# A change to a kernel

A Trainium2 kernel in raw Bass. Each change is traced through the code before it is run; then its result is given, and at the end why.

## The inputs

From the reference program:

~~~python
D_MODEL = 1024
BATCH = 1
SEQ = 512
DEPTH = 1
CHUNK = 64
Q_BLOCK = 128
ROPE_THETA = 500000.0
EPS = 1e-6
NEG = -1e30
MLA_HEADS = 8
MLA_Q_LORA = 384
MLA_KV_LORA = 256
MLA_NOPE = 64
MLA_ROPE = 32
MLA_V = 64
DSA_HEADS = 8
DSA_HEAD_DIM = 64
DSA_ROT = DSA_HEAD_DIM // 4
IDX_HEADS = 8
IDX_DIM = 64
IDX_ROT = IDX_DIM // 4
DSA_TOPK_MAX = 256
N_GROUPS = 8
EXPERTS_PER_GROUP = 4
N_EXPERTS = N_GROUPS * EXPERTS_PER_GROUP
EXPERT_FF = 256
TOPK_IN_GROUP = 2
IN_SIZES = (
    MLA_Q_LORA,
    MLA_KV_LORA,
    MLA_ROPE,
    DSA_HEADS * DSA_HEAD_DIM,
    DSA_HEADS * DSA_HEAD_DIM,
    DSA_HEADS * DSA_HEAD_DIM,
    IDX_HEADS * IDX_DIM,
    IDX_DIM,
    IDX_HEADS,
    D_MODEL,
    D_MODEL,
)
IN_WIDTH = sum(IN_SIZES)
DEPTH_2 = 2
HEAD_DIM = 128
ROT_DIM = HEAD_DIM // 4
DIL_PAIRS = ((128, 1), (512, 4), (2048, 16))
N_GROUPS_2 = len(DIL_PAIRS)
A_HEADS = D_MODEL // HEAD_DIM
A_WIDTH = A_HEADS * HEAD_DIM
A_QKV = N_GROUPS_2 * A_WIDTH
B_KEY = 128
B_VAL = 128
def setup_inputs(seed=0):
    out = dict(first_inputs(seed))
    for name, value in second_inputs(seed + 1).items():
        if name != "x":
            out[name + "_2"] = value
    return out
def setup_inputs(seed=0):
    import zlib
    import numpy as np
    out = dict(_drawn_inputs(seed))
    spreads = {}
    factors = {'mla_q_norm_g': 3.529,
     'mla_kv_norm_g': 2.89,
     'b_router_group': 4.009,
     'b_router_expert': 4.466,
     'q_gain_a_2': 8.0,
     'k_gain_a_2': 8.0,
     'mem_norm_gain_2': 8.0,
     'mem_q_gain_2': 8.0,
     'mem_k_gain_2': 8.0,
     'o_gain_b_2': 8.0}
    for name, (base, spread) in spreads.items():
        noise = np.random.default_rng([zlib.crc32(name.encode()), seed]).standard_normal(out[name].shape)
        drawn = base * np.exp(spread * noise) if base else spread * noise
        out[name] = __import__('jax').numpy.asarray(drawn.astype(out[name].dtype))
    for name, factor in factors.items():
        out[name] = (out[name] * factor).astype(out[name].dtype)
    return out
~~~

## The kernel

This version passes the check below. Parts that the changes do not touch are left out, as marked.

~~~python
from contextlib import ExitStack
import numpy as np
import concourse.bass as bass
from concourse import mybir
F32 = mybir.dt.float32
F32R = mybir.dt.float32r
I32 = mybir.dt.int32
ALU = mybir.AluOpType
ACT = mybir.ActivationFunctionType
AX = mybir.AxisListType
P = 128
T, D = 512, 1024
NT, KD = T // P, D // P
EPS = 1e-6
NEG = -1e30
LOW = -3e38
GONE = -3.4e38
THETA = 500000.0
RAW, SPL = 6, 4
PIECE = 1024
H8 = 8
TOPK = min(256, T // 4)
NGRP, EPG, FF = 8, 4, 256
# ... lines 24 to 75 left out
def build(nc, A, out):
    ctx = ExitStack()
    with ctx:
        def sb(name, shape, dt=F32):
            return ctx.enter_context(nc.sbuf_tensor(name, shape, dt))
        sems = {}
        def S(name):
            if name not in sems:
                sems[name] = ctx.enter_context(nc.semaphore(name))
            return sems[name]
# ... lines 86 to 97 left out
        arena = sb("arena", [P, n_arena])
        pb = ctx.enter_context(nc.psum_tensor("pb", [P, 8, 512], F32))
        ACC = [pb[:, i, :] for i in range(4)]
        TP = [pb[:, 4 + i, :] for i in range(2)]
        SC = [pb[:, 6 + i, :] for i in range(2)]
# ... lines 103 to 141 left out
        chunks = []
        CH = {}
        def chunk(name, srcs, n, at, k, per, nt=NT, mem=False, order=None):
            first = len(pieces)
# ... lines 146 to 223 left out
        TPU, ntp = {}, [0]
# ... lines 225 to 248 left out
            tpu(f"fl{hh}", 4)
        for c in range(3):
            tpu(f"y1{c}", 4)
        AU, nau = {}, 0
# ... lines 253 to 258 stand in the diff
        piece_used = S("piece_used")
        acc_ready = S("acc_ready")
        acc_free = [S(f"acc_free{t}") for t in range(NT)]
        tp_ready = S("tp_ready")
# ... lines 263 to 269 stand in the diff
        top[0] = phase0 + 4096
        qk_tok = take(3072, NT, H8, 96)
        qaT = take(4096, H8, T)
        kaT = take(4096, H8, T)
        v_a = take(2048, NT, 512)
# ... lines 275 to 287 left out
        y_pos = a0 + 8480 + 4096 + 2048 + 512
        y1 = view(y_pos, 4096, NT, D)
        gb = [view(a0 + 12576, 2048, NT, 512),
              view(a0 + 8480, 2048, NT, 512)]
# ... lines 292 to 298 stand in the diff
        kidup = work2[:, 2048:2560].rearrange("p (t c) -> p t c", t=NT)
        ropetmp2 = work2[:, 0:3072]
        wi_s = stat(32).rearrange("p (t h) -> p t h", t=NT)
        max8 = stat(8)
        def norm_cols(n):
# ... lines 304 to 313 left out
        att_mx, att_nm, att_l, att_rl = stat(12), stat(4), stat(4), stat(4)
        w_slot = lambda buf, p, i: buf[:, i, 0:slot_cols(p)]
        def mla_unit(i):
            h, qt = i // NT, i % NT
            kw = P * (qt + 1)
            return dict(q=qaT[0:96, h, qt * P:qt * P + P], k=kaT[0:96, h, 0:kw], mask=cmask[:, 512 - kw:512], scale=96 ** -0.5,
# ... lines 320 to 326 stand in the diff
            return dict(q=qkbT[r0:r0 + 64, h // 2, qt * P:qt * P + P], k=qkbT[r0:r0 + 64, 4 + h // 2, 0:kw], mask=mask, scale=0.125,
                        kw=kw, v=[qkvb[:, b, 1024 + 64 * h:1088 + 64 * h] for b in range(qt + 1)],
                        dv=64, o=o_tokb[:, qt, 64 * h:64 * h + 64], sb=s_sb2, pt=pt2)
        top[0] = a0 + 4096
        c_moe = take(C_MOE - C_BASE)
        before, iota_g, iota_s, iota_p = (const(k, c_moe, C_BASE) for k in ("before", "iota_g", "iota_s", "iota_p"))
# ... lines 333 to 446 left out
        def mem_unit(i):
            h, qt = i // NT, i % NT
            return dict(q=qmT[:, h, qt * P:qt * P + P], k=kmT[:, h, :], mask=None, scale=HD ** -0.5, kw=MEM,
                        v=[vm[:, b, P * h:P * h + P] for b in range(2)], dv=P,
                        o=mix[:, qt, 1024 + P * h:1152 + P * h], sb=ms_sb, pt=mpt)
        def dil_unit(hd, r):
# ... lines 453 to 455 left out
            return dict(s=[(DS[0], q(0), kT[:, b, 0, :], wmask[:, (3 - r) * P:(7 - r) * P], sc(0)),
# ... lines 457 to 459 left out
                        o=mix[:, r, P * hd:P * hd + P], U=AU["dil"] + NT * hd + r)
        DS = [SC[0], SC[1][:, 0:P], SC[1][:, P:2 * P]]
        D_OUT = SC[1][:, 2 * P:3 * P]
        def attention_step(i):
            return ("scores", "probs", "output")[i % 3], i // 3
        AHEAD = 3
        LOOK = 3
# ... lines 467 to 472 stand in the diff
            return ACC[u % 4][:, 0:n]
        block = ctx.enter_context(nc.Block())
        @block.sync
        def _(sp):
# ... lines 477 to 512 left out
        def wait_acc(eng, j, t):
            c = chunks[j]
            if t == c["nt"] - 1:
                eng.wait_ge(piece_used, c["first"] + c["count"])
            else:
                eng.wait_ge(acc_ready, readies[j] + t + 1)
        def wait_tp_read(eng, name, n):
            for par in range(2):
                last = max(u for u in range(TPU[name], TPU[name] + n) if u % 2 == par) if n > 1 or TPU[name] % 2 == par else None
                if last is not None:
                    eng.wait_ge(tp_free[par], last // 2 + 1)
        def wait_used(eng, name):
            eng.wait_ge(piece_used, chunks[CH[name]]["first"] + chunks[CH[name]]["count"])
        def wait_read(eng, name, t):
            eng.wait_ge(acc_free[t], bank_uses[CH[name]][t] + 1)
# ... lines 528 to 535 left out
            def link(ins):
                chain[0] += 1
                ins.then_inc(S("pool_step"), 1)
                pool.wait_ge(S("pool_step"), chain[0])
# ... lines 540 to 662 left out
        def _(act):
            his = [0]
            def feed(p):
                if p >= NP:
                    return
                act.wait_ge(raw_in[p % RAW], 96 * (p // RAW + 1))
                if p >= SPL:
                    act.wait_ge(piece_used, p - SPL + 1)
                act.activation(w_slot(whi, p, p % SPL), w_slot(wraw, p, p % RAW), ACT.Copy).then_inc(hi_done, 1)
# ... lines 672 to 674 left out
            def after(j):
                feed(chunks[j]["first"] + chunks[j]["count"] - 1 + SPL)
            def evac(name, dst, func=ACT.Copy, scale=1.0):
                j = CH[name]
                during(j)
                for t in range(chunks[j]["nt"]):
                    wait_acc(act, j, t)
                    src = ACC[t][:, 0:chunks[j]["n"]]
                    d = dst(t)
                    if len(d.shape) == 3:
                        src = src.rearrange("p (h c) -> p h c", h=d.shape[1])
                    act.activation(d, src, func, scale=scale).then_inc(acc_free[t], 1)
                after(j)
            def hi(name, i, dst, src, gain=None):
                act.wait_ge(tp_ready, TPU[name] + i + 1)
                act.activation(dst, src, ACT.Copy, scale=1.0 if gain is None else gain).then_inc(act_hi, 1)
            def tcopy(name, i, dst, src, scale=1.0):
                u = TPU[name] + i
                act.wait_ge(tp_ready, u + 1)
                act.activation(dst, src, ACT.Copy, scale=scale).then_inc(tp_free[u % 2], 1)
            def tb(name, i):
                return TP[(TPU[name] + i) % 2]
            def sumsq(src, junk, ss, name, t):
                if t:
                    act.wait_ge(norm_ss, so_far(name, 1, t))
                act.activation(junk, src, ACT.Square, accum_out=ss).then_inc(norm_ss, 1)
# ... lines 701 to 703 left out
            def attention(name, unit, n):
                U0 = AU[name]
                def out_of_psum(i):
                    u = unit(i)
                    U = U0 + i
                    act.wait_ge(att_o, U + 1)
                    act.wait_ge(att_r, U + 1)
                    act.activation(u["o"], SC[U % 2][:, 0:u["dv"]], ACT.Copy, scale=att_rl[:, U % 4:U % 4 + 1]
                                   ).then_inc(att_done, 1)
                def exponentials(i):
                    u = unit(i)
                    U = U0 + i
                    act.wait_ge(att_m, U + 1)
                    s = u["sb"][U % len(u["sb"])][:, 0:u["kw"]]
                    masked = u["mask"] is not None
                    act.activation(s, s if masked else scores_out(U, u["kw"]), ACT.Exp, bias=att_nm[:, U % 4:U % 4 + 1],
                                   scale=1.0 if masked else u["scale"],
                                   accum_out=att_l[:, U % 4:U % 4 + 1]).then_inc(att_p, 1)
                for i in range(n + 2):
                    if i < n:
# ... lines 724 to 729 stand in the diff
                        act.wait_ge(head_red, so_far(name, 3, t))
                    wait_read(act, chunk, t)
                    act.activation(sq, tok[:, t, :], ACT.Square).then_inc(head_sq, 1)
                root(name, dst)
# ... lines 734 to 763 left out
            def gate_out(l, c, tmp):
                j = CH[f"gate{l}{THIRDS[l][c]}"]
                for t in range(NT):
                    n = NT * c + t
                    wait_acc(act, j, t)
                    if l == 1 and c < 2:
                        act.activation(ACC[t], ACC[t], ACT.Silu).then_inc(S("silu_in"), 1)
# ... lines 771 to 773 left out
                    act.activation(tmp[n % len(tmp)], ACC[t][:, :], ACT.Silu).then_inc(acc_free[t], 1)
# ... lines 775 to 796 left out
            for name, c0, w in (("cq", 0, 384), ("ckv", 384, 256)):
                for t in range(NT):
                    act.wait_ge(acc_free[t], 2)
# ... lines 800 to 814 left out
            attention("mla", mla_unit, 32)
# ... lines 816 to 818 left out
            for name, tok, c0 in (("idx0", idx, 0), ("idx1", idx, 292), ("qkvb0", qkvb, 0), ("qkvb1", qkvb, 512),
                                  ("qkvb2", qkvb, 1024)):
                evac(name, lambda t: tok[:, t, c0:c0 + chunks[CH[name]]["n"]])
# ... lines 822 to 824 left out
            for i in range(8):
                tcopy("qkb", i, qkbT[:, i, :], tb("qkb", i))
            for n in range(24):
                kw = P * (n // 8 + 2)
                act.wait_ge(S("idx_mm"), n + 1)
# ... lines 830 to 843 stand in the diff
            for i in range(2):
                during(CH[f"ob{i}"])
                after(CH[f"ob{i}"])
            wait_used(act, "gb1")
            for k in range(KD):
                hi("y", k, AT_hi[:, k, :], tb("y", k))
            for i in range(2):
                during(CH[f"out{i}"])
                after(CH[f"out{i}"])
# ... lines 853 to 858 left out
            for t in range(NT):
                act.wait_ge(norm_xs, so_far("ffn", 2, t + 1))
                act.activation(xs_hi[:, t, :], bigt[:, t, :], ACT.Copy).then_inc(S("xs_hi"), 1)
            act.wait_ge(S("rt_exp"), 1)
            act.activation(r_e, r_d, ACT.Exp).then_inc(S("rt_exp_done"), 1)
            memory_squares(0, gen_sil.rearrange("p a b -> p (a b)"))
            act.wait_ge(S("rt_exp"), 2)
            act.activation(r_e2, r_d2, ACT.Exp).then_inc(S("rt_exp_done"), 1)
            act.wait_ge(S("key_mm"), 1)
            act.activation(keyrow, ACC[2], ACT.Copy).then_inc(S("key_row"), 1)
            act.wait_ge(S("rt_comb"), 1)
            act.activation(comb_s[:, :, 0:4], comb4, ACT.Copy).then_inc(S("comb_hi"), 1)
            memory_root(0)
            def feed_in(g, j):
# ... lines 873 to 877 left out
                act.activation(whi[:, p % SPL, :], wraw[:, p % RAW, :], ACT.Copy).then_inc(hi_done, 1)
# ... lines 879 to 881 left out
            def gathered(g, i):
                act.wait_ge(tp_ready, g * 2 + (TPU["moe"] + i + 1))
                for k in range(4):
                    r = act.activation(xg_hi[:, 4 * i + k, :], TP[i][:, k * P:k * P + P], ACT.Copy,
                                       scale=g_ffn[:, 4 * i + k:4 * i + k + 1])
                r.then_inc(act_hi, 1)
            def silu(g, e):
                act.wait_ge(piece_used, g * PPG + (P_MOE + piece_of["gu", e, 3] + 1))
                act.wait_ge(S("hid_done"), g * EPG + (e + 1))
                act.activation(sg_sb[e % 2], ACC[e % 2][:, 0:FF], ACT.Silu).then_inc(S("silu"), 1)
            def hidden_hi(g, e):
                act.wait_ge(S("hd_t"), g * EPG + (e + 1))
                act.activation(hd_hi[e % 2], SC[e % 2][:, 0:FF], ACT.Copy).then_inc(S("hd_hi"), 1)
# ... lines 895 to 898 left out
            def group(g, last):
# ... lines 900 to 916 left out
                for n in range(2):
                    act.activation(y_hi[:, 512 * n:512 * n + 512], ACC[2 + n], ACT.Copy).then_inc(S("y_hi"), 1)
# ... lines 919 to 946 left out
            for hd in range(9):
                for i in range(12):
                    step, r = attention_step(i)
                    if hd:
                        u = dil_unit(hd - 1, r)
                        U = u["U"]
# ... lines 953 to 1068 left out
        def _(dve):
            chain, los = [0], [0]
            def link(ins):
                chain[0] += 1
                ins.then_inc(S("dve_step"), 1)
                dve.wait_ge(S("dve_step"), chain[0])
            def feed(p):
                if p >= NP or lo_by_pool(p):
                    return
                dve.wait_ge(hi_done, p + 1)
                dve.tensor_tensor(w_slot(wlo, p, p % SPL), w_slot(wraw, p, p % RAW), w_slot(whi, p, p % SPL).bitcast(F32),
                                  ALU.subtract).then_inc(lo_done[p % SPL], 1)
# ... lines 1081 to 1083 left out
            def after(j):
                feed(chunks[j]["first"] + chunks[j]["count"] - 1 + SPL)
            def flow(name):
                during(CH[name])
                after(CH[name])
            def lo(name, i, dst, src, hi, gain=None):
# ... lines 1090 to 1096 left out
                r.then_inc(tp_free[u % 2], 1)
# ... lines 1098 to 1122 left out
            def attention(name, unit, n):
                U0 = AU[name]
                def maxima(i):
                    u, U = unit(i), U0 + i
                    r, kw = U % 4, u["kw"]
                    nm, mx = att_nm[:, r:r + 1], att_mx[:, 3 * r:3 * r + 1]
                    dve.wait_ge(att_s, U + 1)
                    if u["mask"] is None:
                        link(dve.tensor_reduce(mx, scores_out(U, kw), AX.X, ALU.max))
                        dve.tensor_scalar(nm, mx, -u["scale"], None, ALU.mult).then_inc(att_m, 1)
                    else:
                        link(dve.tensor_tensor_reduce(u["sb"][U % len(u["sb"])][:, 0:kw], scores_out(U, kw), u["mask"], u["scale"],
                                                      LOW, ALU.add, ALU.max, mx))
                        dve.tensor_scalar(nm, mx, -1.0, None, ALU.mult).then_inc(att_m, 1)
                for i in range(LOOK):
                    maxima(i)
                for i in range(n):
                    u, U = unit(i), U0 + i
                    if i + LOOK < n:
                        maxima(i + LOOK)
                    pt = u["pt"][i % len(u["pt"])]
                    if i >= len(u["pt"]):
                        dve.wait_ge(att_o, U - len(u["pt"]) + 1)
                    tu = TPU[name] + i
                    dve.wait_ge(tp_ready, tu + 1)
# ... lines 1148 to 1153 stand in the diff
                for t in range(NT):
                    wait_acc(dve, j, t)
                    d = dst(t)
                    dve.tensor_tensor(d, ACC[t][:, :], d, ALU.add).then_inc(acc_free[t], 1)
                after(j)
# ... lines 1159 to 1163 left out
            def memory_stage(l, rows, scaled, place):
                name = f"n{l + 2}"
                row_norm(name, NT, D, rows, dst=scaled)
                flow(f"mkv{l}0")
# ... lines 1168 to 1170 left out
                head_norm(f"km{l}", km_tok, 2, mg[l][:, P:2 * P], msq)
                flow(f"qm{l}")
                head_norm(f"qm{l}", qm_tok, NT, mg[l][:, 0:P], msq)
                flow(f"mkv{l}1")
                attention(f"mat{l}", mem_unit, 16)
# ... lines 1176 to 1182 stand in the diff
                        dve.wait_ge(S("silu_in"), NT * c + t + 1)
                        dve.tensor_tensor(m, m, ACC[t], ALU.mult).then_inc(acc_free[t], 1)
                        continue
                    wait_read(dve, f"gate{l}{i}", t)
                    dve.tensor_tensor(m, m, tmp[(NT * c + t) % len(tmp)], ALU.mult).then_inc(S(f"gated{l}"), 1)
# ... lines 1188 to 1226 left out
            for name in ("idx0", "idx1", "qkvb0", "qkvb1", "qkvb2"):
                flow(name)
            dve.wait_ge(S("b_rot"), 2)
            dve.wait_ge(tp_ready, TPU["ki"] + 1)
            for n in range(24):
                qt, h = 1 + n // 8, n % 8
                kw = P * (qt + 1)
                sc, w = score[:, qt - 1, 0:kw], wi_s[:, qt, h:h + 1]
                dve.wait_ge(S("idx_relu"), n + 1)
                if h == 0:
                    dve.tensor_scalar(sc, rel[n % 2][:, 0:kw], w, None, ALU.mult).then_inc(S("idx_add"), 1)
                else:
                    dve.wait_ge(S("idx_add"), n)
                    dve.scalar_tensor_tensor(sc, rel[n % 2][:, 0:kw], w, sc, ALU.mult, ALU.add).then_inc(S("idx_add"), 1)
# ... lines 1241 to 1246 stand in the diff
                    qt, r = 1 + n // ROUNDS, n % ROUNDS
                    kw = P * (qt + 1)
                    sc, left = score[:, qt - 1, 0:kw], tk[:, 0:kw]
                    src = left if r else sc
                    link(dve.max(max8, src))
                    link(dve.match_replace(left, max8, src, GONE))
# ... lines 1253 to 1263 stand in the diff
                            wait_read(dve, "g" + name[1:], t)
# ... lines 1265 to 1275 stand in the diff
                j = CH[f"ob{i}"]
                during(j)
# ... lines 1278 to 1283 stand in the diff
                    y = y1[:, t, 512 * i:512 * i + 512]
                    wait_read(dve, f"ob{i}", t)
                    dve.tensor_tensor(y, y, gb[i][:, t, :], ALU.add).then_inc(S("y_sum"), 1)
                after(j)
            for k in range(KD):
# ... lines 1289 to 1297 left out
            link(dve.tensor_tensor(lg, ACC[0][:, 0:NT * 40].rearrange("p (t c) -> p t c", t=NT), rows(b_rt, 40), ALU.add))
# ... lines 1299 to 1483 left out
            for hd in range(9):
                for i in range(12):
                    step, r = attention_step(i)
                    if hd:
                        u = dil_unit(hd - 1, r)
                        U = u["U"]
# ... lines 1490 to 1578 left out
            for hh in range(2):
# ... lines 1580 to 1584 left out
                for i in range(4):
                    H = 4 * hh + i
# ... lines 1587 to 1618 left out
                def collect(m):
# ... lines 1620 to 1627 left out
                    elif i <= 7:
                        half = 1 << i - 1
                        mask = halves(lmask[:, i - 1, :], half)[1].bitcast(I32).unsqueeze(1).broadcast_to([P, NT, 64 // half, half])
# ... lines 1631 to 1639 left out
                first, end = 36 * hh, 36 * hh + 36
# ... lines 1641 to 1647 left out
                for n in range(first, end):
# ... lines 1649 to 1652 left out
                    H = n // 9
# ... lines 1654 to 1675 left out
        def _(pe):
            PASSES = lambda ah, al, bh, bl: ((ah, bh), (ah, bl), (al, bh))
            def project_piece(name, i):
                for t in range(chunks[CH[name]]["nt"]):
                    project_tile(name, i, t)
            def project_tile(name, i, t):
                j = CH[name]
                c = chunks[j]
                n, per, nt = c["n"], c["per"], c["nt"]
                p = c["first"] + i
                if t == 0:
                    pe.wait_ge(lo_done[p % SPL], p // SPL + 1)
                if i == 0 and bank_uses[j][t]:
                    pe.wait_ge(acc_free[t], bank_uses[j][t])
                for kk in range(per):
                    kc = i * per + kk
                    cols = slice(t * P, t * P + P)
                    ah, al = ((AT_mem_hi[:, kc, cols], AT_mem_lo[:, kc, cols]) if c["mem"] else
                              (AT_hi[:, (c["at"] + kc) % 12, cols], AT_lo[:, (c["at"] + kc) % 12, cols]))
                    bh, bl = (w[:, p % SPL, kk * n:kk * n + n] for w in (whi, wlo))
                    for q, (a, b) in enumerate(PASSES(ah, al, bh, bl)):
                        mm = pe.matmul(ACC[t][:, 0:n], a, b, start=kc == 0 and q == 0,
                                       stop=i == c["count"] - 1 and kk == per - 1 and q == 2)
                if t == nt - 1:
                    mm.then_inc(piece_used, 1)
                elif i == c["count"] - 1:
                    mm.then_inc(acc_ready, 1)
            def project(name, operand=None):
                c = chunks[CH[name]]
                if isinstance(operand, str):
                    operand = range(TPU[operand], TPU[operand] + c["count"] * c["per"])
                for i in range(c["count"]):
                    if operand is not None:
                        for u in operand[i * c["per"]:(i + 1) * c["per"]]:
                            pe.wait_ge(tp_free[u % 2], u // 2 + 1)
                    project_piece(name, i)
            def transposes(name, i, blocks):
                u = TPU[name] + i
                if u >= 2:
                    pe.wait_ge(tp_free[u % 2], u // 2)
                at = 0
                for b in blocks:
                    tr = pe.transpose(TP[u % 2][0:b.shape[1], at:at + P], b, ident)
                    at += P
                tr.then_inc(tp_ready, 1)
# ... lines 1721 to 1725 left out
            def attention(name, unit, n):
                U0 = AU[name]
                def scores(i):
                    u, U = unit(i), U0 + i
                    pe.matmul(scores_out(U, u["kw"]), u["q"], u["k"], start=True, stop=True).then_inc(att_s, 1)
                def probs_t(i):
                    u, U = unit(i), U0 + i
                    pe.wait_ge(att_p, U + 1)
                    s = u["sb"][U % len(u["sb"])]
                    transposes(name, i, [s[:, P * b:P * b + P] for b in range(u["kw"] // P)])
                def output(i):
                    u, U = unit(i), U0 + i
# ... lines 1738 to 1744 stand in the diff
                    mm.then_inc(att_o, 1)
                for i in range(LOOK):
                    scores(i)
                for i in range(n + 1):
# ... lines 1749 to 1754 stand in the diff
            def read_all(name):
                for t in range(chunks[CH[name]]["nt"]):
                    wait_read(pe, name, t)
            def memory_t(l):
                rows_t(f"mem{l}", KD, lambda t: memx[l][:, t, :], nt=2)
            def memory_stage(l, rows):
                project(f"mkv{l}0", f"mem{l}")
                rows_t(f"n{l + 2}", KD, rows)
                project(f"qm{l}", f"n{l + 2}")
                for name, tok, nt in ((f"km{l}", km_tok, 2), (f"qm{l}", qm_tok, NT)):
                    if tok is qm_tok:
                        project(f"mkv{l}1")
# ... lines 1767 to 1799 left out
            wait_tp_read(pe, "ka", H8)
# ... lines 1801 to 1804 left out
            pe.wait_ge(att_done, AU["mla"] + 32)
# ... lines 1806 to 1822 left out
            for n in range(24):
                qt, h = 1 + n // 8, n % 8
                r0 = 64 * (h % 2)
                kw = P * (qt + 1)
                if n >= 2:
# ... lines 1828 to 1840 stand in the diff
            project("ob1")
            pe.wait_ge(S("y_sum"), 2 * NT)
            for k in range(KD):
                transposes("y", k, [y1[:, t, P * k:P * k + P] for t in range(NT)])
            project("out0", "y")
            project("out1")
# ... lines 1847 to 1851 left out
            read_all("out1")
            for t in range(NT):
                for k in range(KD):
                    mm = pe.matmul(ACC[0][:, 40 * t:40 * t + 40], h2T[:, k, t * P:t * P + P], w_rt[:, k, :],
                                   start=k == 0, stop=k == KD - 1)
            mm.then_inc(S("rt_mm"), 1)
            pe.wait_ge(S("rt_oneh"), 1)
            for t in range(NT):
                for b in range(t + 1):
                    mm = pe.matmul(ACC[1][:, 8 * t:8 * t + 8], before if b == t else ones, oneh[:, b, :],
                                   start=b == 0, stop=b == t)
            mm.then_inc(S("rank_mm"), 1)
            pe.wait_ge(S("rt_over"), 1)
            pe.matmul(ACC[1][:, 64:64 + NT], ones, r_over, start=True, stop=True).then_inc(S("over_mm"), 1)
            pe.wait_ge(S("key_b"), 1)
            for t in range(NT):
                mm = pe.matmul(ACC[2][:, t * P:t * P + P], keyb[:, t, :], ident, start=True, stop=True)
            mm.then_inc(S("key_mm"), 1)
# ... lines 1870 to 1875 left out
            def gather(g, i):
                pe.wait_ge(tp_free[i], g + (TPU["moe"] // 2))
                for k in range(4):
                    n = 0
                    cols = slice((4 * i + k) * P, (4 * i + k) * P + P)
                    for part in (xs_hi, xs_lo):
                        for t in range(NT):
                            mm = pe.matmul(TP[i][:, k * P:k * P + P], part[:, t, cols], pick[:, t, :], start=n == 0, stop=n == 7)
                            n += 1
                mm.then_inc(tp_ready, 1)
            def slot_weights(g):
                for t in range(NT):
                    mm = pe.matmul(ACC[1][:, 0:2 * EPG], pick[:, t, :], comb_s[:, t, :], start=t == 0, stop=t == NT - 1)
                mm.then_inc(S("ws_mm"), 1)
            def gate_up(g, e, qs):
                for q in qs:
# ... lines 1892 to 1896 left out
                    if e == 0 and q % 2 == 0:
                        pe.wait_ge(tp_free[q // 2], g + (TPU["moe"] // 2 + 1))
                    for kk in range(2):
                        k = 2 * q + kk
                        bh, bl = (w[:, s, kk * 512:kk * 512 + 512] for w in (whi, wlo))
                        for n, (a, b) in enumerate(PASSES(xg_hi[:, k, :], xg_lo[:, k, :], bh, bl)):
                            mm = pe.matmul(ACC[e % 2], a, b, start=k == 0 and n == 0, stop=k == 7 and n == 2)
                    mm.then_inc(piece_used, 1)
# ... lines 1905 to 1911 left out
            def down(g, e):
                for b in range(2):
# ... lines 1914 to 1916 left out
                    for n in range(2):
# ... lines 1918 to 1920 left out
                        for q, (x, y) in enumerate(PASSES(hd_hi[e % 2][:, b * P:b * P + P], hd_lo[e % 2][:, b * P:b * P + P], bh, bl)):
                            mm = pe.matmul(ACC[2 + n], x, y, start=e == 0 and b == 0 and q == 0, stop=e == 3 and b == 1 and q == 2)
                    mm.then_inc(piece_used, 1)
            def scatter(g, tiles):
                for i in tiles:
# ... lines 1926 to 1931 left out
                    for q, y in enumerate((y_hi, y_lo)):
                        mm = pe.matmul(SC[i % 2], put[:, t * P:t * P + P], y[:, 512 * n:512 * n + 512], start=q == 0, stop=q == 1)
                    mm.then_inc(S("sc_ready"), 1)
# ... lines 1935 to 1971 left out
            with pe.If(pe.value_load(flag[0:1, 0:1], min_val=0, max_val=T) > 0):
                with pe.Fori(0, NGRP * EPG) as e:
                    pe.wait_ge(S("gen_in"), e * 48 + 48)
                    for f in range(2):
                        for w in range(2):
                            for k in range(KD):
                                mm = pe.matmul(ACC[2 * w + f], gen_gu[:, w, k, f * P:f * P + P], h2T[:, k, :],
                                               start=k == 0, stop=k == KD - 1)
                    mm.then_inc(S("gen_gu"), 1)
                    pe.wait_ge(S("gen_hid"), e + 2)
                    for i in range(2 * NT):
                        t, n = i // 2, i % 2
                        pe.wait_ge(S("gen_add"), e * 8 + (i + 1))
                        for f in range(2):
                            mm = pe.matmul(SC[i % 2], gen_hid[:, f, t * P:t * P + P], gen_d[:, f, 512 * n:512 * n + 512],
                                           start=f == 0, stop=f == 1)
                        mm.then_inc(S("gen_y"), 1)
# ... lines 1989 to 1992 left out
            for hd in range(9):
                for i in range(12):
                    step, r = attention_step(i)
                    if hd:
                        u = dil_unit(hd - 1, r)
                        U, name = u["U"], f"da{r}_{hd - 1}"
                        if step == "scores":
                            if r == 0:
# ... lines 2001 to 2007 stand in the diff
                        elif step == "probs":
                            pe.wait_ge(att_p, U + 1)
                            transposes(name, 0, [d_s[:, P * b:P * b + P] for b in range(4)])
                            transposes(name, 1, [d_s[:, P * b:P * b + P] for b in (4, 5)])
                        else:
                            wait_tp_read(pe, name, 2)
                            for b, v in enumerate(u["v"]):
                                mm = pe.matmul(D_OUT, d_pt[:, P * b:P * b + P], v, start=b == 0, stop=b == 5)
                            mm.then_inc(att_o, 1)
                    if hd == 8:
                        project_piece(f"gate0{THIRDS[0][i // 4]}", i % 4)
# ... lines 2019 to 2021 left out
                    project_piece(f"{'qkv'[i // 4]}d{hd}", i % 4)
# ... lines 2023 to 2036 left out
            for hh in range(2):
# ... lines 2038 to 2053 left out
                for h in range(4):
                    H = 4 * hh + h
                    for i in range(10):
# ... lines 2057 to 2075 left out
                        for c0, s, rhs in blocks:
# ... lines 2077 to 2079 left out
                            mm = pe.matmul(dst, tile(k, s), rhs, start=True, stop=True)
                        mm.then_inc(S("gl_mm"), 1)
# ... lines 2082 to 2086 left out
                    for t in range(NT):
                        for s in range(t + 1):
                            mm = pe.matmul(TP[H % 2][:, t * P:t * P + P], lA[:, s, t * P:t * P + P], lv[:, s, P * h:P * h + P],
                                           start=s == 0, stop=s == t)
                    mm.then_inc(S("gl_o"), 1)
# ... lines 2092 to 2124 left out
~~~

## The check

Each version is built for the chip and then run in the instruction-level simulator with its race detector on. The run must end, and the outputs must be finite and agree with the reference within bounds. A version can fail by a data race, a semaphore race, a deadlock, NaN or inf, wrong values, a read of memory that it has not written, or a refusal by the build. The simulator fills memory that was never written with NaN and refuses most reads of bytes that still belong to an earlier tile. The race detector takes semaphore waits and drains, with what follows from them, as order. Queue order serves between TensorE's matmuls and transposes, except in the row-tile case below; on another engine it does not order a compute instruction's write after an earlier compute instruction's read, whatever the distance. It also counts as data races, when nothing orders them, two engines on one PSUM bank and 32-partition quadrant, reads included; two matmuls from different row tiles of one tiling mode into one bank and quadrant; and two Pool instructions in which different Q7 cores both read or both write the same 16 partitions, the cores being counted from each operand's start partition. A wait on an engine's compute instruction covers its earlier compute instructions. Most reads of SBUF or PSUM bytes last written under another tensor's name are refused, padding included.

## Change 1, to the kernel above

~~~diff
--- before.py
+++ after.py
@@ -253,6 +253,8 @@
         for name, n in (("mla", 32), ("dsa", 32), ("mat0", 16), ("dil", 32), ("mat1", 16)):
             AU[name] = nau
             nau += n
+        def outs(U):
+            return U - 32 if U >= AU["dsa"] + 32 else min(U, AU["dsa"])
         raw_in = [S(f"raw_in{i}") for i in range(RAW)]
         hi_done = S("hi_done")
         lo_done = [S(f"lo_done{i}") for i in range(SPL)]
@@ -263,7 +265,7 @@
         tp_free = [S(f"tp_free{i}") for i in range(2)]
         act_hi = S("act_hi")
         att_s, att_m, att_p = S("att_s"), S("att_m"), S("att_p")
-        att_r, att_o, att_done = S("att_r"), S("att_o"), S("att_done")
+        att_r, att_o, att_done, att_c = S("att_r"), S("att_o"), S("att_done"), S("att_c")
         phase = S("phase")
         xr = take(4096, NT, D)
         cqkv = view(phase0, 2688, NT, 672)
@@ -292,7 +294,7 @@
         x1 = view(a0, 4096, NT, D)
         work2 = view(y_pos + 4096, 3072)
         assert y_pos + 4096 + 3072 <= n_arena
-        s_sb2 = [work2[:, 512 * i:512 * i + 512] for i in range(4)]
+        s_sb2 = [work2[:, 512 * i:512 * i + 512] for i in range(2)]
         pt2 = [work2[:, 2048:2560], work2[:, 2560:3072]]
         rel = [work2[:, 0:512], work2[:, 512:1024]]
         tk = work2[:, 1024:1536]
@@ -320,7 +322,7 @@
                         kw=kw, v=[v_a[:, b, 64 * h:64 * h + 64] for b in range(qt + 1)],
                         dv=64, o=o_tok[:, qt, 64 * h:64 * h + 64], sb=att_s_sb, pt=att_pt)
         def dsa_unit(i):
-            h, qt = i // NT, i % NT
+            h, qt = i % H8, i // H8
             kw = P * (qt + 1)
             r0 = 64 * (h % 2)
             mask = cmask[:, 384:512] if qt == 0 else score[:, qt - 1, 0:kw]
@@ -467,6 +469,10 @@
         def gate_steps(hh):
             pairs = [(f"gate1{i}", q, t) for i in GATES[hh] for q in range(4) for t in range(NT)]
             return [(2 + 2 * s if hh == 0 else 1 + s + 4 * (s // 16),) + step for s, step in enumerate(pairs)]
+        def tiles_of(*names):
+            return [(nm, q, t) for nm in names for q in range(chunks[CH[nm]]["count"]) for t in range(NT)]
+        BESIDE_INDEX = tiles_of("ga0", "ga1")[:24]
+        BESIDE_DSA = tiles_of("gb0", "gb1")
         def halving(m):
             return 9 * (m // 10) + max(m % 10, 1) - 1
         def scores_out(u, n):
@@ -724,6 +730,30 @@
                         exponentials(i)
                     if i >= 2:
                         out_of_psum(i - 2)
+            def attention_beside(name, unit, n, tiles):
+                U0 = AU[name]
+                def out_of_psum(i):
+                    u, U, tu = unit(i), U0 + i, TPU[name] + i
+                    act.wait_ge(att_o, U + 1)
+                    act.wait_ge(att_r, U + 1)
+                    act.activation(u["o"], TP[tu % 2][:, 0:u["dv"]], ACT.Copy, scale=att_rl[:, U % 4:U % 4 + 1]
+                                   ).then_inc(tp_free[tu % 2], 1)
+                for i in range(n + 1):
+                    if i < n:
+                        u, U = unit(i), U0 + i
+                        act.wait_ge(att_m, U + 1)
+                        s = u["sb"][U % len(u["sb"])][:, 0:u["kw"]]
+                        act.activation(s, s, ACT.Exp, bias=att_nm[:, U % 4:U % 4 + 1],
+                                       accum_out=att_l[:, U % 4:U % 4 + 1]).then_inc(att_p, 1)
+                    if i == 16:
+                        for t in range(NT):
+                            wait_acc(act, CH["gb0"], t)
+                            act.activation(gb[0][:, t, :], ACC[t], ACT.Copy).then_inc(acc_free[t], 1)
+                    if i:
+                        out_of_psum(i - 1)
+                        nm, q, t = tiles[i - 1]
+                        if t == NT - 1:
+                            feed(chunks[CH[nm]]["first"] + q + SPL)
             def head_norm(name, chunk, tok, nt, dst, sq):
                 for t in range(nt):
                     if t:
@@ -830,14 +860,28 @@
                 if n >= 2:
                     act.wait_ge(S("idx_add"), n - 1)
                 act.activation(rel[n % 2][:, 0:kw], SC[n % 2][:, 0:kw], ACT.Relu, scale=0.125).then_inc(S("idx_relu"), 1)
-            for i in range(2):
-                evac(f"ga{i}", lambda t: y1[:, t, 512 * i:512 * i + 512], ACT.Sigmoid)
+                if n:
+                    nm, q, t = BESIDE_INDEX[n - 1]
+                    if nm == "ga0" and q == 3:
+                        wait_acc(act, CH["ga0"], t)
+                        act.activation(y1[:, t, 0:512], ACC[t], ACT.Sigmoid).then_inc(acc_free[t], 1)
+                    if t == NT - 1:
+                        feed(chunks[CH[nm]]["first"] + q + SPL)
+            j = CH["ga1"]
+            feed(chunks[j]["first"] + 1 + SPL)
+            feed(chunks[j]["first"] + 2 + SPL)
+            for t in range(NT):
+                wait_acc(act, j, t)
+                act.activation(y1[:, t, 512:1024], ACC[t], ACT.Sigmoid).then_inc(acc_free[t], 1)
+            after(j)
             for i in range(2):
                 during(CH[f"oa{i}"])
                 after(CH[f"oa{i}"])
-            evac("gb0", lambda t: gb[0][:, t, :], ACT.Sigmoid)
-            attention("dsa", dsa_unit, 32)
-            evac("gb1", lambda t: gb[1][:, t, :], ACT.Sigmoid)
+            attention_beside("dsa", dsa_unit, 32, BESIDE_DSA)
+            for t in range(NT):
+                wait_acc(act, CH["gb1"], t)
+                act.activation(gb[1][:, t, :], ACC[t], ACT.Sigmoid).then_inc(acc_free[t], 1)
+            act.activation(gb[0], gb[0], ACT.Sigmoid).then_inc(S("gb0_sig"), 1)
             wait_used(act, "oa1")
             for k in range(4):
                 hi("ob", k, AT_hi[:, 8 + k, :], tb("ob", k))
@@ -1148,6 +1192,32 @@
                     dve.tensor_copy(pt[:, 0:u["kw"]], TP[tu % 2][:, 0:u["kw"]]).then_inc(tp_free[tu % 2], 1)
                     dve.wait_ge(att_p, U + 1)
                     dve.reciprocal(att_rl[:, U % 4:U % 4 + 1], att_l[:, U % 4:U % 4 + 1]).then_inc(att_r, 1)
+            def attention_beside(name, unit, n, tiles, between):
+                U0 = AU[name]
+                def maxima(i):
+                    u, U = unit(i), U0 + i
+                    r, kw = U % 4, u["kw"]
+                    nm, mx = att_nm[:, r:r + 1], att_mx[:, 3 * r:3 * r + 1]
+                    dve.wait_ge(att_s, U + 1)
+                    link(dve.tensor_tensor_reduce(u["sb"][U % len(u["sb"])][:, 0:kw], SC[U % 2][:, 0:kw], u["mask"], u["scale"],
+                                                  LOW, ALU.add, ALU.max, mx))
+                    dve.tensor_scalar(nm, mx, -1.0, None, ALU.mult).then_inc(att_m, 1)
+                maxima(0)
+                for i in range(n):
+                    u, U, tu = unit(i), U0 + i, TPU[name] + i
+                    if i + 1 < n:
+                        maxima(i + 1)
+                    pt = u["pt"][i % len(u["pt"])]
+                    if i >= len(u["pt"]):
+                        dve.wait_ge(att_o, U - len(u["pt"]) + 1)
+                    dve.wait_ge(tp_ready, tu + 1)
+                    dve.tensor_copy(pt[:, 0:u["kw"]], TP[tu % 2][:, 0:u["kw"]]).then_inc(att_c, 1)
+                    dve.wait_ge(att_p, U + 1)
+                    dve.reciprocal(att_rl[:, U % 4:U % 4 + 1], att_l[:, U % 4:U % 4 + 1]).then_inc(att_r, 1)
+                    nm, q, t = tiles[i]
+                    if t == NT - 1:
+                        feed(chunks[CH[nm]]["first"] + q + SPL)
+                    between(i)
             def accumulate(name, dst, fed=0):
                 j = CH[name]
                 during(j, fed)
@@ -1176,7 +1246,7 @@
             def gate(l, c, tmp):
                 i = THIRDS[l][c]
                 if l == 0 and i == 1:
-                    dve.wait_ge(att_done, AU["dil"] + 32)
+                    dve.wait_ge(att_done, outs(AU["dil"] + 32))
                 for t in range(NT):
                     m = mix[:, t, 512 * i:512 * i + 512]
                     if l == 1 and c < 2:
@@ -1241,6 +1311,10 @@
                 if h == 7:
                     dve.wait_ge(S("idx_add"), n + 1)
                     link(dve.tensor_tensor(sc[:, kw - P:kw], sc[:, kw - P:kw], cmask[:, 384:512], ALU.add))
+                if n:
+                    nm, q, t = BESIDE_INDEX[n - 1]
+                    if t == NT - 1:
+                        feed(chunks[CH[nm]]["first"] + q + SPL)
             ROUNDS = TOPK // 8
             def top_rounds(first, count):
                 for n in range(first, first + count):
@@ -1253,11 +1327,11 @@
                     if r == ROUNDS - 1:
                         link(dve.tensor_tensor(sc, left, sc, ALU.is_equal))
                         link(dve.tensor_scalar(sc, sc, NEG, None, ALU.mult))
-            done = 0
-            some = -(-(NT - 1) * ROUNDS // sum(chunks[CH[name]]["count"] for name in ("ga0", "ga1", "oa0", "oa1", "gb0")))
-            for name in ("ga0", "ga1", "oa0", "oa1", "gb0"):
+            done, early = 0, 2 * ROUNDS
+            some = early // 7
+            for name in ("ga1", "oa0", "oa1"):
                 j = CH[name]
-                for q in range(chunks[j]["count"]):
+                for q in range(1 if name == "ga1" else 0, chunks[j]["count"]):
                     if name[0] == "o" and q == chunks[j]["count"] - 1:
                         for t in range(NT):
                             wait_acc(dve, j, t)
@@ -1265,11 +1339,12 @@
                             y = y1[:, t, 512 * int(name[2]):512 * int(name[2]) + 512]
                             dve.tensor_tensor(y, ACC[t][:, :], y, ALU.mult).then_inc(acc_free[t], 1)
                     feed(chunks[j]["first"] + q + SPL)
-                    more = min(some, (NT - 1) * ROUNDS - done)
+                    more = min(some, early - done)
                     top_rounds(done, more)
                     done += more
-            attention("dsa", dsa_unit, 32)
-            flow("gb1")
+            top_rounds(done, early - done)
+            attention_beside("dsa", dsa_unit, 32, BESIDE_DSA,
+                             lambda i: top_rounds(early + i - 2, 1) if 2 <= i < 2 + ROUNDS else None)
             for k in range(4):
                 lo("ob", k, AT_lo[:, 8 + k, :], tb("ob", k), AT_hi[:, 8 + k, :])
             for i in range(2):
@@ -1278,6 +1353,8 @@
                 for t in range(NT):
                     wait_acc(dve, j, t)
                     wait_read(dve, f"gb{i}", t)
+                    if i == 0:
+                        dve.wait_ge(S("gb0_sig"), 1)
                     b = gb[i][:, t, :]
                     dve.tensor_tensor(b, ACC[t][:, :], b, ALU.mult).then_inc(acc_free[t], 1)
                 for t in range(NT):
@@ -1738,7 +1815,7 @@
                     tu = TPU[name] + i
                     pe.wait_ge(tp_free[tu % 2], tu // 2 + 1)
                     if U >= 2:
-                        pe.wait_ge(att_done, U - 1)
+                        pe.wait_ge(att_done, outs(U - 1))
                     pt, nb = u["pt"][i % len(u["pt"])], u["kw"] // P
                     for b in range(nb):
                         mm = pe.matmul(SC[U % 2][:, 0:u["dv"]], pt[:, P * b:P * b + P], u["v"][b], start=b == 0, stop=b == nb - 1)
@@ -1749,6 +1826,34 @@
                     if i + LOOK < n:
                         scores(i + LOOK)
                     if i < n:
+                        probs_t(i)
+                    if i:
+                        output(i - 1)
+            def attention_beside(name, unit, n, tiles):
+                U0 = AU[name]
+                def scores(i):
+                    u, U = unit(i), U0 + i
+                    if i >= 2:
+                        pe.wait_ge(att_m, U - 1)
+                    pe.matmul(SC[U % 2][:, 0:u["kw"]], u["q"], u["k"], start=True, stop=True).then_inc(att_s, 1)
+                def probs_t(i):
+                    u, U = unit(i), U0 + i
+                    pe.wait_ge(att_p, U + 1)
+                    s = u["sb"][U % len(u["sb"])]
+                    transposes(name, i, [s[:, P * b:P * b + P] for b in range(u["kw"] // P)])
+                def output(i):
+                    u, U, tu = unit(i), U0 + i, TPU[name] + i
+                    pe.wait_ge(att_c, i + 1)
+                    pt, nb = u["pt"][i % len(u["pt"])], u["kw"] // P
+                    for b in range(nb):
+                        mm = pe.matmul(TP[tu % 2][:, 0:u["dv"]], pt[:, P * b:P * b + P], u["v"][b], start=b == 0, stop=b == nb - 1)
+                    mm.then_inc(att_o, 1)
+                scores(0)
+                for i in range(n + 1):
+                    if i + 1 < n:
+                        scores(i + 1)
+                    if i < n:
+                        project_tile(*tiles[i])
                         probs_t(i)
                     if i:
                         output(i - 1)
@@ -1828,13 +1933,14 @@
                     pe.wait_ge(S("idx_relu"), n - 1)
                 pe.matmul(SC[n % 2][:, 0:kw], qiT[r0:r0 + 64, h // 2, qt * P:qt * P + P], kiT[r0:r0 + 64, 0:kw],
                           start=True, stop=True).then_inc(S("idx_mm"), 1)
-            for name in ("ga0", "ga1", "oa0", "oa1", "gb0"):
+                project_tile(*BESIDE_INDEX[n])
+            for i in (2, 3):
+                project_piece("ga1", i)
+            for name in ("oa0", "oa1"):
                 project(name)
             pe.wait_ge(S("idx_relu"), 24)
-            read_all("gb0")
-            attention("dsa", dsa_unit, 32)
-            project("gb1")
-            pe.wait_ge(att_done, AU["dsa"] + 32)
+            attention_beside("dsa", dsa_unit, 32, BESIDE_DSA)
+            wait_tp_read(pe, "dsa", 32)
             for k in range(4):
                 transposes("ob", k, [o_tokb[:, t, P * k:P * k + P] for t in range(NT)])
             project("ob0", "ob")
@@ -2001,7 +2107,7 @@
                                 wait_tp_read(pe, f"dk_{hd - 1}", 3)
                                 read_all(f"vd{hd - 1}")
                             if U > AU["dil"]:
-                                pe.wait_ge(att_done, U)
+                                pe.wait_ge(att_done, outs(U))
                             for dst, q, k, _, _ in u["s"]:
                                 mm = pe.matmul(dst[:, 0:k.shape[1]], q, k, start=True, stop=True)
                             mm.then_inc(att_s, 1)
~~~

### Trace

1. Hunks in order.
- `outs(U)` remaps `att_done` thresholds.
- `att_c` is a new semaphore.
- `s_sb2` shrinks from four to two 512-word buffers.
- `dsa_unit` becomes query-tile major, `h = i % 8`.
- `tiles_of`, `BESIDE_INDEX` (24 tiles of ga0, ga1) and `BESIDE_DSA` (32 tiles of gb0, gb1) are added.
- Act gets `attention_beside`, in-loop sigmoids of ga0 into y1, and a late sigmoid of gb[0] with `gb0_sig`.
- DVE gets `attention_beside`, feeds in the index loop, and 32 early top-k rounds with the rest inside dsa.
- PE puts scores in SC, outputs in TP, and projection tiles in ACC. `read_all("gb0")` and one `att_done` wait go.
- Waits in mat, dil and gate use `outs`.

2. `outs`. The AU values are mla 0, dsa 32, mat0 64, dil 80, mat1 112. dsa now adds nothing to `att_done`. For mat0, U=64 gives outs(63)=min(63,32)=32 and U=65 gives outs(64)=32. U=66 gives outs(65)=33, exactly unit 64's increment. dil at U=81 gives 49, which is 32+16+1. The gate gives outs(112)=80, again exact. mat1 at U=114 gives outs(113)=81. Uses in omitted lines cannot be checked; all printed ones agree.

3. Tile counts. With n=512 and `PIECE` 1024, per is 2, so ga and gb have 4 pieces each and oa has 2. `BESIDE_INDEX` is 16 ga0 tiles plus ga1 pieces 0 and 1. PE follows with ga1 pieces 2 and 3. `BESIDE_DSA` is exactly 32 tiles, one per unit.

4. Is every weight piece fed once and in order? Act and DVE in the index loop handle tile n-1 up to 22, thus ga0 q0..3 and ga1 q0. Act then feeds ga1 1, 2 and `after(j)` gives 3. DVE runs `range(1, 4)` for ga1. Both then do oa0 and oa1, and the dsa loops feed gb0 and gb1 at tiles 3, 7, ... 31. The removed `flow("gb1")` is replaced. Pool's share of the lo parts is left out.

5. Can the index loop stall? At n=4 Act waits `piece_used` for ga0 q0, which PE tile 3 gives after idx_mm 4. PE at n=4 needs `idx_relu` 3. DVE at n=4 adds, and Act's relu(4) needs only `idx_add` 3. ga1 q0 t0 (n=16) needs `acc_free[0]`, given by Act at n=13. At n=19, t=3 needs Act at n=16, which needs idx_mm 17 and ga0's tile 15. No cycle.

6. Does y1, written earlier, hit live index data? y1 starts at a0+15136; work2 follows at y_pos+4096. The full layout is omitted, but the sum 8480+4096+2048+512 puts y1 after the blocks summed. The index loop starts behind PE's `att_done` 32 wait. The printed lines show no overlap.

7. Top-k. TOPK is 128, ROUNDS 16, early 32, some 4. Seven trips give 28 rounds, and `top_rounds(28, 4)` completes tiles 1 and 2. Rounds 32..47 run at i=2..17. `maxima(24)`, the first to read score tile 3, is issued at i=23. Both final writes are linked. With four buffers `tk` (1024:1536) would meet s_sb2[2]; the two kept end at 1024.

8. s_sb2 reuse. `maxima(i+1)` writes the buffer of unit i-1. DVE at trip i-1 waited `tp_ready` (PE's transposes) and `att_p` (Act's exp). For units 0 and 1 the buffers are `rel`, whose readers are DVE instructions followed by linked waits, and whose Act writes were waited on through `idx_relu`.

9. SC reuse. Unit i writes SC[U % 2] after `att_m >= U-1`, which unit i-2's `tensor_scalar` raises behind its linked reduction. Units 0 and 1 follow `idx_relu` 24. Row tiles: r0=64*(i%2) and the bank is also i%2 since U0=32, so one bank always sees one row tile. The index loop pairs them the same way.

10. TP reuse. Transposes(i) fill TP[tu%2]; DVE copies and raises `att_c` to i+1; PE waits that and overwrites 64 columns; Act waits `att_o` and `att_r`, reads, and raises `tp_free`. Transposes(i+2) wait for that. One increment per unit keeps the counts. The Trainium skill's PSUM page makes any two engines on one bank and quadrant a collision; each handover here has a wait.

11. Statistics. `att_l[U%4]` is rewritten by exp(i+4), after Act has waited `att_r` of unit i+2. `att_rl[U%4]` at trip i follows `tp_ready(i)`, whose transposes waited for `tp_free` of unit i-2, covering Act's read of unit i-4. `att_nm` is covered by `att_p`. `att_mx` has linked waits between. pt2 waits `att_o` of unit i-2.

12. Is there a deadlock at unit 16, where gb1 starts? PE trip 16 does scores(17) needing `att_m` of unit 15, then tile 16 needing `acc_free[0]`. Act trip 16 first needs maxima(16), which DVE issues at the start of trip 15 from scores PE gave in trip 15. Act then waits gb0's last tile, also PE trip 15, and copies, releasing PE. Act needs `att_o` 15, which needs `att_c` 16 and `att_p` 16. DVE issued copy and reciprocal before its feed. The circle does not close. DVE trip 31 waits on Act's trip 32 and PE's `output(31)`.

13. gb[0] at a0+12576 is written mid-dsa. The old code wrote it before dsa, so no dsa operand can lie there. Any index operand is past, since Act waited idx_mm 24.

14. The in-place sigmoid of gb[0] reads Act's own copies. Is queue order all there is? No. Copy(t) raises `acc_free[t]`; PE's gb1 tile waits it; Act waits gb1's `acc_ready` or `piece_used` in `wait_acc` before the sigmoid. That is a semaphore path for all four tiles. DVE waits `gb0_sig` before reading b. gb[1] is written after `att_o` of unit 31, so PE's reads are over.

15. o_tokb. The removed `att_done` wait is replaced by `wait_tp_read(pe, "dsa", 32)`, covering Act's last write on both parities. ob0's tiles wait `acc_free` from gb1's evacuation. The transposes' sources are therefore complete.

16. Weighing. No printed access is left unordered, no count is off, and no wait closes a circle. The riskiest new access is the gb[0] sigmoid over same-engine copies, closed by `wait_acc(act, CH["gb1"], t)`. Next is the output written over the transposed probabilities, closed by `pe.wait_ge(att_c, i + 1)`. What remains is Pool's and SP's omitted lines. The forecast is that the version passes.

Verdict before the run: it passes the check (chance of passing: 86 in 100).

### Result

The version passed the check. It also gave the right result on a Trainium2 chip.

## Why change 1 passed

A near version failed with a data race:

~~~text
RaceCondition: Single-core race (core 0)
WRITE(arena) without proper synchronization with prior op READ(arena) which is DVE instruction #382, but this WRITE is only synchronized with DVE instructions through #379.
Prior Instruction I-5454 : DVE Max out=[dt.float32@small_set+32:[[720, 128], [1, 8]]] in=[dt.float32@arena_set+21280:[[23760, 128], [1, 512]]]  update:S[dve_step]++1
[cut]
~~~

From that version to this one:

~~~diff
--- before.py
+++ after.py
@@ -255,5 +255,5 @@
             nau += n
         def outs(U):
-            return U - 32 if U >= AU["dsa"] + 32 else U
+            return U - 32 if U >= AU["dsa"] + 32 else min(U, AU["dsa"])
         raw_in = [S(f"raw_in{i}") for i in range(RAW)]
         hi_done = S("hi_done")
@@ -295,5 +295,5 @@
         work2 = view(y_pos + 4096, 3072)
         assert y_pos + 4096 + 3072 <= n_arena
-        s_sb2 = [work2[:, 512 * i:512 * i + 512] for i in range(4)]
+        s_sb2 = [work2[:, 512 * i:512 * i + 512] for i in range(2)]
         pt2 = [work2[:, 2048:2560], work2[:, 2560:3072]]
         rel = [work2[:, 0:512], work2[:, 512:1024]]
@@ -746,14 +746,13 @@
                         act.activation(s, s, ACT.Exp, bias=att_nm[:, U % 4:U % 4 + 1],
                                        accum_out=att_l[:, U % 4:U % 4 + 1]).then_inc(att_p, 1)
-                    if i:
-                        out_of_psum(i - 1)
-                    if i:
-                        nm, q, t = tiles[i - 1]
-                        if t == NT - 1:
-                            feed(chunks[CH[nm]]["first"] + q + SPL)
                     if i == 16:
                         for t in range(NT):
                             wait_acc(act, CH["gb0"], t)
                             act.activation(gb[0][:, t, :], ACC[t], ACT.Copy).then_inc(acc_free[t], 1)
+                    if i:
+                        out_of_psum(i - 1)
+                        nm, q, t = tiles[i - 1]
+                        if t == NT - 1:
+                            feed(chunks[CH[nm]]["first"] + q + SPL)
             def head_norm(name, chunk, tok, nt, dst, sq):
                 for t in range(nt):
~~~

The tightest spot is scratch shared between the DSA softmax and the top-k rounds that now run inside it. `tk = work2[:, 1024:1536]` is read and rewritten by `top_rounds`. The line that keeps it apart is `s_sb2 = [work2[:, 512 * i:512 * i + 512] for i in range(2)]`, which ends at column 1024.

With `range(4)`, `s_sb2[2]` is exactly `tk`. Before the change all rounds preceded DSA, so sharing was harmless. Now DVE trip i issues `maxima(i + 1)`, copy and reciprocal, then one round. The in-place exponential `act.activation(s, s, ACT.Exp, ...)` of unit i+1 waits only for `att_m`, so nothing holds it behind that round.

The message fits: DVE #382 is a Max over 512 columns, the width of the rounds moved into DSA. The write is ordered only through #379. In a trip without a feed, the `tensor_scalar` raising `att_m` stands three instructions before the Max, with copy and reciprocal between. The writer is cut off. Likely it is an Act exponential on `s_sb2[2]`, for instance unit 6 beside trip 5's round, since DVE's own later writes follow `link`'s wait.

The rule comes from the check: only semaphore waits and drains order accesses across engines. Beyond ordering, such a write would share live bytes with top-k state; that harm on a chip was not run.

The trace in hindsight. Step 7 decided it: "With four buffers `tk` (1024:1536) would meet s_sb2[2]; the two kept end at 1024". It did not name the Act exponential as the unordered writer, and step 16 ranked other accesses as riskiest.

One slip, in step 5: "relu(4) needs only `idx_add` 3". It also waits `idx_mm` 5, through `act.wait_ge(S("idx_mm"), n + 1)`. PE issues that matmul before tile 4, so the conclusion stands.

Recounts agree for steps 2, 3, 7 and 12: outs(63) = 32, outs(112) = 80, 7 × 4 = 28 rounds plus 4, and the last 16 at i = 2 to 17.

Steps 6 and 13 leaned on an omitted arena layout, and step 4 left Pool's share open. The pass settles these for the simulator; the chip run gave the right result too.

To carry over. When a phase is moved to run inside another, list every scratch view both use and compare their column ranges, counting each rotating buffer, and include in-place writes by an engine that waits for neither phase's last reader.
